# A change to a kernel

A Trainium2 kernel in raw Bass. Each change is traced through the code before it is run; then its result is given, and at the end why.

## The inputs

From the reference program:

~~~python
D_MODEL = 1024
BATCH = 1
SEQ = 256
DEPTH = 2
CTX_LEN = 256
GRID_W = 64
EPS = 1e-6
MLA_HEADS = 4
MLA_Q_RANK = 256
MLA_KV_RANK = 128
MLA_NOPE = 64
MLA_ROPE = 32
MLA_V = 64
ROPE_BASE = 10000.0
Q_BLOCK = 128
NA_HEADS = 4
NA_DIM = 64
NA_KR = 8
NA_KC = 16
ML_HEADS = 4
ML_QK = 64
ML_V = 128
ML_CHUNK = 128
N_EXPERTS = 16
D_EXPERT = 1024
EC_FACTOR = 2
MLA_W = MLA_HEADS * MLA_V
NA_W = NA_HEADS * NA_DIM
ML_W = ML_HEADS * ML_V
IN_SIZES = (MLA_Q_RANK, MLA_KV_RANK, MLA_ROPE,
            NA_W, NA_W, NA_W,
            ML_HEADS * ML_QK, ML_HEADS * ML_QK, ML_W, ML_W, 4 * ML_HEADS,
            3 * D_MODEL)
D_IN = sum(IN_SIZES)
kernel_name = 'hybrid_mla_natten_mlstm_ecmoe_diffusion'
_drawn_inputs = setup_inputs
def setup_inputs(seed: int = 0) -> dict:
    key = jax.random.key(seed)
    ks = iter(jax.random.split(key, 32))
    nrm = lambda shape, scale: jax.random.normal(next(ks), shape, jnp.float32) * scale
    L, D = DEPTH, D_MODEL
    f_bias = jnp.linspace(3.0, 6.0, ML_HEADS)
    gate_base = jnp.concatenate([jnp.zeros(ML_HEADS), f_bias, jnp.zeros(ML_HEADS), f_bias])
    return {
        'x': nrm((BATCH, SEQ, D), 1.0),
        'c': nrm((BATCH, D), 1.0),
        'ctx': nrm((BATCH, CTX_LEN, D), 1.0),
        'c_ctx': nrm((D,), 1.0),
        'w_mod': nrm((L, D, 6 * D), 0.5 * D ** -0.5),
        'b_mod': nrm((L, 6 * D), 0.02),
        'g_pre1': 1.0 + nrm((L, D), 0.02),
        'g_post1': 1.0 + nrm((L, D), 0.02),
        'g_pre2': 1.0 + nrm((L, D), 0.02),
        'g_post2': 1.0 + nrm((L, D), 0.02),
        'w_in': nrm((L, D, D_IN), D ** -0.5),
        'g_q': 1.0 + nrm((L, MLA_Q_RANK), 0.02),
        'g_kv': 1.0 + nrm((L, MLA_KV_RANK), 0.02),
        'w_uq': nrm((L, MLA_Q_RANK, MLA_HEADS, MLA_NOPE + MLA_ROPE), MLA_Q_RANK ** -0.5),
        'w_ukv': nrm((L, MLA_KV_RANK, MLA_HEADS, MLA_NOPE + MLA_V), MLA_KV_RANK ** -0.5),
        'rpb': nrm((L, NA_HEADS, 2 * NA_KR - 1, 2 * NA_KC - 1), 0.1),
        'b_ml_gates': gate_base + nrm((L, 4 * ML_HEADS), 0.1),
        'g_ml': 1.0 + nrm((L, ML_W), 0.02),
        'w_br_mla': nrm((L, MLA_W, D), MLA_W ** -0.5),
        'w_br_na': nrm((L, NA_W, D), NA_W ** -0.5),
        'w_br_ml': nrm((L, ML_W, D), ML_W ** -0.5),
        'w_out': nrm((L, D, D), D ** -0.5),
        'w_router': nrm((L, D, N_EXPERTS), D ** -0.5),
        'w_e1': nrm((L, N_EXPERTS, D, D_EXPERT), D ** -0.5),
        'w_e3': nrm((L, N_EXPERTS, D, D_EXPERT), D ** -0.5),
        'w_e2': nrm((L, N_EXPERTS, D_EXPERT, D), D_EXPERT ** -0.5),
    }
def setup_inputs(seed=0):
    import zlib
    import numpy as np
    out = dict(_drawn_inputs(seed))
    spreads = {}
    factors = {'g_post2': 3.091, 'g_q': 7.716, 'g_kv': 2.715, 'rpb': 5.281}
    for name, (base, spread) in spreads.items():
        noise = np.random.default_rng([zlib.crc32(name.encode()), seed]).standard_normal(out[name].shape)
        drawn = base * np.exp(spread * noise) if base else spread * noise
        out[name] = jnp.asarray(drawn.astype(out[name].dtype))
    for name, factor in factors.items():
        out[name] = (out[name] * factor).astype(out[name].dtype)
    return out
~~~

## The kernel

This version passes the check below. Parts that the changes do not touch are left out, as marked.

~~~python
from contextlib import ExitStack
import numpy as np
import concourse.bass as bass
from concourse import mybir
F32 = mybir.dt.float32
ALU = mybir.AluOpType
ACT = mybir.ActivationFunctionType
AX = mybir.AxisListType
P = 128
D = 1024
KD = D // P
CTX = 256
SEQ = 256
T = CTX + SEQ
EPS = 1e-6
NEG = -1e30
GRID_W = 64
HEADS = 4
# ... lines 19 to 21 left out
QK = NOPE + ROPE
NA_KR, NA_KC = 8, 16
RPB_R, RPB_C = 2 * NA_KR - 1, 2 * NA_KC - 1
ML_V = 128
# ... lines 26 to 32 stand in the diff
C_MQ, C_MK, C_MV, C_MO, C_MG, C_BG = 1184, 1440, 1696, 2208, 2720, 2736
MOD_GROUPS = [(l, g) for l in range(2) for g in range(3)]
def rope_table():
    t = np.arange(SEQ)
# ... lines 37 to 43 left out
class Layer:
    def __init__(self, n):
# ... lines 46 to 49 left out
        self.tq = slice(self.t0, T)
        self.nt = len(self.chunks)
        self.ns = len(self.streams)
        self.units = [(kind, 2 * hp + i, t) for kind in ("mla", "na") for hp in range(HEADS // 2) for t in self.chunks
# ... lines 54 to 57 left out
        self.NW = D // self.NT
UNITS0, PAIRS0 = 32, 8
LAYER0 = dict(
    params_mg=16, params=64, wgp_ready=1, wuqr_ready=1, v_ones=1, rel_loaded=16 * 2 * HEADS, rel_ready=1,
    n1_rstd=4, n1_xn=4, n1_tr=KD, n1_lat=KD, n1_ctx=KD, n2_rstd=4, router_scaled=1, shift_ready=1, xt_lo=4, xt_hi=4, xt_act=4, xt_dve=4,
    abs_f=1, log1p=1, rows_ready=1, rows_tr=1, cols_ready=1, sc_ready=HEADS, e1_ready=4 * PAIRS0,
# ... lines 64 to 70 stand in the diff
    hid_ready=N_EXP, hid_tr=N_EXP, hidT_ready=N_EXP, y_taken=N_EXP,
    scattered=32, ya_added=25, post2_squared=4,
)
def before(name, l):
    return LAYER0[name] * l
# ... lines 76 to 79 left out
def weight_loads(layer):
    loads = [("mod", *MOD_GROUPS[0], k) for k in range(KD)] if layer == 0 else []
    for c, ks in zip((C_MQ, C_MK, C_MV, C_MV + BLK, C_NQ, C_NK, C_NV), FIRST_SUMMED):
# ... lines 83 to 91 left out
    for jp in range(KD // 2):
# ... lines 93 to 102 left out
def ring_loads(layer):
    return [w for w in weight_loads(layer) if w[0] != "branch"]
# ... lines 105 to 123 left out
def pj_index(l, name):
    if l == 0 and name in ("gate_parts", "mq0"):
        return int(name == "gate_parts")
    return l * len(PROJECTIONS) + PROJECTIONS.index(name)
GROUPS = N_EXP // GROUP
EXPERT_LOADS = []
for _e in range(N_EXP + 1):
    if _e < N_EXP:
        EXPERT_LOADS += [(_e, m, q) for m in range(2) for q in range(4)]
    if _e:
        EXPERT_LOADS += [(_e - 1, 2, q) for q in range(4)]
BASE = []
_n = 0
# ... lines 137 to 146 stand in the diff
    for l in range(2):
        spare = [None] * len(ring_loads(l)) + [SPARE[l].get(j) for j in range(len(EXPERT_LOADS))]
        for name in spare:
            slot = name
            if name is None:
                slot, turn = turn % SLOTS, turn + 1
            count[slot] = count.get(slot, 0) + 1
            PREVIOUS.append(last.get(slot))
            last[slot] = len(SLOT_OF)
# ... lines 156 to 161 stand in the diff
    order = [(w, None) for w in weight_loads(l)]
    experts = [(("expert", l, *a), j) for j, a in enumerate(EXPERT_LOADS)]
    def pick(js):
        return [experts[j] for j in js]
# ... lines 166 to 175 stand in the diff
             rpb, b_ml_gates, g_ml, w_br_mla, w_br_na, w_br_ml, w_out, w_router, w_e1, w_e3, w_e2, rope, out):
    with ExitStack() as stack:
        def sb(name, *shape):
            return stack.enter_context(nc.sbuf_tensor(name, [P, *shape], F32))
        sems = {}
        def sem(name):
            if name not in sems:
                sems[name] = stack.enter_context(nc.semaphore(name))
            return sems[name]
# ... lines 185 to 190 stand in the diff
            return rows[:, 2 - 2 * l + (g - 1 if l == 0 else 2 - g), :]
        ident = sb("ident", P)
        ones = sb("ones", P)
        mixer_consts = sb("mixer_consts", 2176)
        mask_f = mixer_consts[:, 0:512]
        mask_b = mixer_consts[:, 512:1152]
        wukv = mixer_consts[:, 1152:1664].rearrange("p (a n) -> p a n", a=2)
        rope_t = mixer_consts[:, 1664:2176].rearrange("p (a n) -> p a n", a=2)
        iota = sb("iota", CAP)
        wuq = sb("wuq", 2, HEADS, QK + ROPE)
        wrt = sb("wrt", KD, 2 * N_EXP)
        sum4 = sb("sum4", ROPE)
        sum4_turned = sb("sum4_turned", ROPE)
        mgw = sb("mgw", KD, 32)
# ... lines 205 to 210 left out
        pick = sb("pick", 2, 32)
# ... lines 212 to 216 left out
        def view(at, *dims):
            n = int(np.prod(dims))
            assert at + n <= ARENA, (at, dims)
            v = arena[:, at:at + n]
            if len(dims) == 1:
                return v
            names = "abcde"[:len(dims)]
            return v.rearrange(f"p ({' '.join(names)}) -> p {' '.join(names)}",
                               **{k: d for k, d in zip(names, dims)})
        hT = view(0, KD, T)
        mT = view(4096, HEADS, T)
# ... lines 228 to 231 left out
        aT = {"mla": view(6144, 2, T), "na": view(7168, 2, T)}
# ... lines 233 to 258 left out
        early = [view(at, T) for at in (10240, 10752, 11264, 11776, 21520, 22032)]
# ... lines 260 to 263 left out
        merged = view(8192, KD, T)
        sg_m = [view(14352 + 512 * b, T) for b in range(3)]
        tmp_m = view(15888, T)
# ... lines 267 to 279 left out
        G2s = [view(8192, 2, D), view(7168, 2, D)]
        junk2 = view(18432, D)
# ... lines 282 to 288 left out
        msk = view(22912, SEQ)
        csum = view(23168, SEQ)
        pmT = view(23424, 2, 32)
        shl = view(23488, 2, N_EXP)
# ... lines 293 to 304 stand in the diff
                       "xst1": view(10240, SLOT), "merged_end": view(10240, SLOT), "gains": view(19968, SLOT)}
        def w_slot(n):
            s = SLOT_OF[n]
            return spare_slots[s] if isinstance(s, str) else ring[:, s, :]
        def landed(n):
            return sem(f"weights_landed_{SLOT_OF[n]}")
        maxima = nc.dram_tensor("maxima", [2, 2 * HEADS, T], F32)
        used = sem("weights_used")
# ... lines 313 to 315 left out
        def _(sp):
            for s, src in ((1, x), (0, ctx)):
                sp.dma_start(X[:, 2 * s:2 * s + 2, :], src.rearrange("a (c p) d -> p (a c) d", p=P)).then_inc(sem("x_loaded"), 16)
            sp.dma_start(vrow[0:8, :], c.rearrange("a (k p) -> (a k) p", p=P)).then_inc(small, 16)
            sp.dma_start(vrow[8:16, :], c_ctx.rearrange("(k p) -> k p", p=P)).then_inc(small, 16)
            sp.dma_start(vrow[16:20, :], g_q.rearrange("l (k p) -> (l k) p", p=P)).then_inc(small, 16)
            sp.dma_start(vrow[20:22, :], g_kv).then_inc(small, 16)
            sp.dma_start(vrow[22:30, :], g_ml.rearrange("l (k p) -> (l k) p", p=P)).then_inc(small, 16)
            sp.dma_start(rope_t[64:96, :, :], rope).then_inc(small, 16)
            def spare_free(l, name):
                if name[:3] == "mix" and name[3:].isdigit():
# ... lines 327 to 332 stand in the diff
                    sp.wait_ge(sem("roped"), before("roped", l) + 1)
                    sp.wait_ge(sem("proj_ready"), pj_index(l, "v3") + 1)
                elif name == "old_rows":
                    sp.wait_ge(sem("mod_tr"), 6)
                elif name == "ya0":
                    if l:
                        sp.wait_ge(sem("merged"), before("merged", l) + KD)
                    else:
                        sp.wait_ge(sem("x_post1"), 2)
                elif name in ("ya1", "gains"):
                    sp.wait_ge(sem("x_post1"), before("x_post1", l) + layers[l].nt)
                elif name == "yg":
                    sp.wait_ge(sem("n2_rstd"), before("n2_rstd", l) + layers[l].nt)
                    sp.wait_ge(sem("mod_summed"), 4)
                elif name == "xst1":
                    sp.wait_ge(sem("logit_parts"), before("logit_parts", l) + 2)
                else:
                    sp.wait_ge(sem("wo_ready"), before("wo_ready", l) + 4 * layers[l].nt)
            def load(n, dst, src):
                if isinstance(SLOT_OF[n], str):
                    spare_free(0 if n < BASE[1] else 1, SLOT_OF[n])
                elif PREVIOUS[n] is not None:
                    sp.wait_ge(used, PREVIOUS[n] + 1)
                sp.dma_start(dst, src).then_inc(landed(n), 16)
            for l in range(2):
                n_ring, n_expert = BASE[l], BASE[l] + len(ring_loads(l))
                for (kind, lw, *a), j in issue_order(l):
                    if kind == "mod4":
                        sp.wait_ge(sem("mg_branch"), 24)
                        if a[0] >= 4:
                            sp.wait_ge(sem("mod_part"), 3 * KD + a[0] - 3)
# ... lines 364 to 368 left out
                    if kind == "branch":
                        jp = a[0]
# ... lines 371 to 373 left out
                            sp.wait_ge(sem("mg_branch"), before("mg_branch", l) + 6 * (jp - 1))
                        cols = slice(jp * BLK, (jp + 1) * BLK)
# ... lines 376 to 380 left out
                    if kind == "max":
                        L, half = layers[l], a[0]
                        if half == 0:
                            sp.wait_ge(sem("rows_ready"), before("rows_ready", l) + 1)
                            for d in range(2):
                                dst = maxima[l].rearrange("(h d) t -> d h t", d=2)[d][:, L.tq]
# ... lines 387 to 409 left out
        def _(pool):
            done = [0]
            def own(ins):
                done[0] += 1
                ins.then_inc(sem("pool_own"), 1)
                pool.wait_ge(sem("pool_own"), done[0])
# ... lines 416 to 427 left out
            def mod_rows_load(o):
# ... lines 429 to 431 left out
                gains = {0: (None, g_pre1), 1: (g_post1, None), 2: (g_pre2, g_post2)}[g]
# ... lines 433 to 449 left out
            def mod_rows(o):
                mod_rows_load(o)
                mod_rows_wait()
# ... lines 453 to 501 left out
            def rope_weights(l):
# ... lines 503 to 507 left out
                pool.nop().then_inc(sem("wuqr_ready"), 1)
# ... lines 509 to 515 left out
            def rel_bias(l):
                pool.wait_ge(sem("sc_ready"), before("sc_ready", l) + HEADS)
                for r in range(2):
                    for h in range(HEADS):
                        at = ((l * HEADS + h) * RPB_R + NA_KR - 1 - 2 - r) * RPB_C + NA_KC - GRID_W
                        src = bass.AP(rpb.tensor, at, [[1, GRID_W], [RPB_C, 6], [1, GRID_W]])
                        pool.dma_start(BT[64 * r:64 * r + 64, h, :, :], src).then_inc(sem("rel_loaded"), 16)
                pool.wait_ge(sem("rel_loaded"), before("rel_loaded", l) + 16 * 2 * HEADS)
                half = NA_KC // 2
# ... lines 525 to 531 left out
                pool.nop().then_inc(sem("rel_ready"), 1)
# ... lines 533 to 540 left out
            gates_weights(0)
            v_ones(0)
            params_mla(0)
            mod_rows(1)
# ... lines 545 to 553 stand in the diff
                for s in layers[l].streams:
                    for kh in range(2):
                        ks = slice(4 * kh, 4 * kh + 4)
                        sc = modT[:, l, SC2 // 2, :, 2 * (SC2 % 2) + kh, s:s + 1]
                        sh = modT[:, l, SH2 // 2, :, 2 * (SH2 % 2) + kh, s:s + 1]
                        own(pool.tensor_tensor(wrs[:, s, ks, :], wrt[:, ks, :], sc.to_broadcast([P, 4, 2 * N_EXP]), ALU.mult))
                        own(pool.tensor_tensor(wsh[:, s, ks, :], wrt[:, ks, 0:N_EXP], sh.to_broadcast([P, 4, N_EXP]), ALU.mult))
                pool.nop().then_inc(sem("router_scaled"), 1)
            for l, L in enumerate(layers):
# ... lines 563 to 570 left out
                for g in range(GROUPS):
# ... lines 572 to 580 left out
                    pool.nop().then_inc(sem("weighted"), 1)
                    if g == 0:
                        pool.wait_ge(used, expert_load(l, 3, 0, 3) + 1 if l else expert_load(l, 2, 0, 3) + 1)
# ... lines 584 to 590 left out
        def _(pe):
            taken = [0]
            def next_slot():
                n = taken[0]
                taken[0] += 1
                pe.wait_ge(landed(n), 16 * USE[n])
                return w_slot(n)
# ... lines 598 to 608 left out
            def mods_done(l, u):
                mods = mods_summed(l, u - 2) + mods_summed(l, u - 1)
                if mods:
                    o, k = mods[-1]
                    pe.wait_ge(sem("mod_part"), KD * (o - 1) + k + 1)
                taken[0] += len(mods)
                return len(mods)
# ... lines 616 to 624 left out
            def merge_mods(l, u):
                if l == 0 and u == 7:
                    mod_turn(1)
                for o, first in SUMMED[l].items():
                    if u == first + KD:
                        mod_sum(o, mod_acc)
                    if u == first + KD + 2:
                        mod_turn(o)
            def mod_turn(o):
                l, g = MOD_GROUPS[o]
                src = mod_tmp[:, :] if g == 0 else gate_row(l, g)
# ... lines 636 to 638 left out
                for b in range(4):
                    cols = slice(128 * b, 128 * b + 128) if g == 0 else paired(b)
# ... lines 641 to 670 left out
                mm.then_inc(sem("proj_ready"), 1)
                slot_done[0] += release
            def blk(w, n=BLK):
                return w[:, 0:KD * n].rearrange("p (k n) -> p k n", k=KD)
# ... lines 675 to 680 left out
            for l, L in enumerate(layers):
                tq = L.tq
# ... lines 683 to 708 left out
                        pe.wait_ge(sem("n1_lat"), k + 1)
                        pe.wait_ge(sem("n1_ctx"), k + 1)
                        mm = pe.matmul(ps[:, PROJECTION_BANK[pj_index(0, "mq0")], :], w[:, k, 0:P], hT[:, k, :],
                                       start=k == 0, stop=k == KD - 1)
                    mm.then_inc(sem("proj_ready"), 1)
# ... lines 714 to 723 left out
                    mm.then_inc(sem("proj_ready"), 1)
# ... lines 725 to 835 left out
                    .then_inc(sem("proj_ready"), 1)
# ... lines 837 to 880 left out
                def turn(i):
                    kind, h, t = L.units[i]
                    nk_ = 4 if t >= 2 else 2
# ... lines 884 to 889 left out
                def values(i):
                    kind, h, t = L.units[i]
                    nk_ = 4 if t >= 2 else 2
# ... lines 893 to 895 left out
                        pe.wait_ge(sem("attn_o"), before("attn_o", l) + i // 2 - 1)
# ... lines 897 to 900 left out
                    mm.then_inc(sem("attn_v"), 1)
                def gate_products(n0, n1):
                    for n in range(n0, n1):
# ... lines 904 to 914 left out
                        if k == KD - 1:
                            mm.then_inc(sem("proj_ready"), 1)
                        if n % (2 * KD) == 0:
                            mm.then_inc(used, 1)
# ... lines 919 to 921 left out
                for i in range(nu + 2):
# ... lines 923 to 928 left out
                    if i < nu:
                        if i < nu // 2:
                            score(i)
                        elif i % 2 == 0:
# ... lines 933 to 935 left out
                    if 1 <= i <= nu:
                        turn(i - 1)
                    if i >= 3 and i % 2:
                        values(i - 3)
# ... lines 940 to 974 stand in the diff
                        for half in range(2):
                            g = si * 2 + half
                            if which == 1 and g >= 2:
                                pe.wait_ge(sem("g1_taken"), before("g1_taken", l) + g - 1)
                            r = 32 * ((2 if which == 2 else 0) + half) + s
                            pe.matmul(ps[:, gate_bank(which, g), :], ident[:, r:r + 1].to_broadcast([P, P]), row,
                                      start=True, stop=True).then_inc(sem(f"g{which}_ready"), 1)
                pe.wait_ge(sem("merged"), before("merged", l) + KD)
                wo = [blk(next_slot()) for nb in range(D // BLK)]
                o = 0
                for t in L.chunks:
                    for nb in range(D // BLK):
# ... lines 987 to 995 left out
                        for k in range(KD):
                            mm = pe.matmul(ps[:, o % 6, 0:BLK], merged[:, k, t * P:(t + 1) * P], wo[nb][:, k, :],
                                           start=k == 0, stop=k == KD - 1)
                            if k == 0 and t == L.chunks[-1] and nb:
                                mm.then_inc(used, 1)
# ... lines 1001 to 1008 left out
                pe.nop().then_inc(used, 1)
# ... lines 1010 to 1102 left out
                def scatter(g):
# ... lines 1104 to 1106 left out
                    for o in range(NB_):
                        si, c2, half = o // 4, (o // 2) % 2, o % 2
# ... lines 1109 to 1112 left out
                def sums_into_banks(os):
                    for o in os:
                        si, c2, half = o // 4, (o // 2) % 2, o % 2
# ... lines 1116 to 1118 left out
                def last_scatter():
                    pe.wait_ge(sem("y_taken"), before("y_taken", l) + N_EXP)
                    pe.wait_ge(sem("y_half"), l + 1)
                    for o in range(NB_):
                        si, c2, half = o // 4, (o // 2) % 2, o % 2
# ... lines 1124 to 1208 left out
        def _(act):
            done = [0]
            def own(ins):
                done[0] += 1
                ins.then_inc(sem("act_own"), 1)
                act.wait_ge(sem("act_own"), done[0])
            def copy(o, i):
                return act.activation(o, i, ACT.Copy)
# ... lines 1217 to 1221 left out
            def mod_cols(o):
                l, g = MOD_GROUPS[o]
                act.wait_ge(sem("mod_tr"), o + 1)
                src = ps[:, 7, :].rearrange("p (b j r) -> p b j r", b=4, r=32)[:, :, :, 0:2]
# ... lines 1226 to 1242 left out
                act.wait_ge(sem("proj_ready"), i + 1)
# ... lines 1244 to 1257 left out
            for l, L in enumerate(layers):
                tq, nt = L.tq, L.nt
# ... lines 1260 to 1272 left out
                            .then_inc(sem("n1_ctx"), 1)
# ... lines 1274 to 1338 left out
                for j, (name, n_) in ((1, ("ckv_sum", P)), (0, ("cq_sum", Q_RANK))):
                    b = bank(l, name)
                    cols = tq if j == 0 else slice(0, T)
# ... lines 1342 to 1361 left out
                def pt_copy(i):
                    n_ = T if L.units[i][2] >= 2 else CTX
                    act.wait_ge(sem("attn_tr"), before("attn_tr", l) + i + 1)
                    if i >= 2:
                        act.wait_ge(sem("attn_v"), before("attn_v", l) + i // 2)
                    copy(PT[i % 2][:, 0:n_], ps[:, 2 + i % 2, 0:n_]).then_inc(sem("attn_pt"), 1)
                nu = len(L.units)
                for i in range(nu + 1):
                    if i < nu:
                        n_ = T if L.units[i][2] >= 2 else CTX
# ... lines 1372 to 1376 left out
                    if i >= 1:
                        pt_copy(i - 1)
                    for f in range(6):
                        if i < nu and gate_step(f, nu) == i:
# ... lines 1381 to 1393 stand in the diff
                        mod_cols(5 if l else 2)
                exp_ln()
                def gate_rows_taken(which, G):
                    for si, s in enumerate(L.streams):
                        for half in range(2):
                            act.wait_ge(sem(f"g{which}_ready"), before(f"g{which}_ready", l) + 2 * si + half + 1)
                            copy(G[:, s, 512 * half:512 * half + 512], ps[:, gate_bank(which, 2 * si + half), :]).then_inc(sem(f"g{which}_taken"), 1)
                def post_stat(which, t, y, junk):
                    own(act.activation(junk, y, ACT.Square, accum_out=stat[:, 40 + t:41 + t]))
                    rstd(stat[:, 40 + t:41 + t], stat[:, 40 + t:41 + t], D).then_inc(sem(f"post{which}_rstd"), 1)
                o = 0
                for j, t in enumerate(L.chunks):
# ... lines 1406 to 1419 left out
                    rstd(stat[:, 40 + t:41 + t], stat[:, 40 + t:41 + t], D).then_inc(sem("post1_rstd"), 1)
# ... lines 1421 to 1424 left out
                def parts_taken(js, n):
                    cols = slice(L.chunks[js[0]] * P, (L.chunks[js[-1]] + 1) * P)
                    act.wait_ge(sem("logit_parts"), before("logit_parts", l) + n)
                    copy(lgT[:, cols], ps[:, parts_bank(L, js[-1]), cols]).then_inc(sem("lgT_ready"), 1)
# ... lines 1429 to 1520 left out
        def _(dve):
            done = [0]
            def own(ins):
                done[0] += 1
                ins.then_inc(sem("dve_own"), 1)
                dve.wait_ge(sem("dve_own"), done[0])
            def mod_row(o):
                l, g = MOD_GROUPS[o]
                dst = mod_tmp[:, :] if g == 0 else gate_row(l, g)
# ... lines 1530 to 1554 left out
            def mod4_part(k):
# ... lines 1556 to 1559 left out
                for j in range(4):
                    cols = slice(512 * j, 512 * j + 512)
# ... lines 1562 to 1582 left out
            for l, L in enumerate(layers):
                tq, nt = L.tq, L.nt
# ... lines 1585 to 1596 left out
                            .then_inc(sem("n1_lat"), 1)
# ... lines 1598 to 1613 left out
                for d in range(2):
                    rows = slice(32 * d, 32 * d + 32)
# ... lines 1616 to 1723 left out
                dve.wait_ge(sem("proj_taken"), pj_index(l, "q3") + 1)
# ... lines 1725 to 1727 left out
                dve.tensor_tensor(ql, ql, qrt[64:96, :, :], ALU.add).then_inc(sem("roped"), 1)
# ... lines 1729 to 1747 left out
                def head(i):
                    kind, h, t = L.units[i]
                    dve.wait_ge(sem("attn_v"), before("attn_v", l) + i // 2 + 1)
                    to, o = aT[kind][:, h // 2, t * P:(t + 1) * P], ps[:, 4 + i // 2 % 2, 0:P]
                    if kind == "na":
                        to, o = turned_rows(to), o.rearrange("p (r c) -> p r c", c=GRID_W)
                    dve.tensor_copy(to, o).then_inc(sem("attn_o"), 1)
                nu = len(L.units)
                for i in range(nu + 3):
                    if 1 <= i <= nu:
                        normalise(i - 1)
                    if i < nu // 2:
                        row_max(i)
                    elif i < nu and i % 2 == 0:
                        row_max(i)
# ... lines 1763 to 1780 stand in the diff
                        else:
# ... lines 1782 to 1789 stand in the diff
                    s = t // 2
                    if t % 2 == 0:
                        dve.wait_ge(sem(f"g{which}_taken"), before(f"g{which}_taken", l) + 2 * L.streams.index(s) + 2)
                    dve.wait_ge(sem(f"post{which}_rstd"), before(f"post{which}_rstd", l) + j + 1)
                    own(dve.scalar_tensor_tensor(out=tmp, in0=Y[:, t, :], scalar=stat[:, 40 + t:41 + t], in1=G[:, s, :],
                                                 op0=ALU.mult, op1=ALU.mult))
                    dve.tensor_tensor(X[:, t, :], X[:, t, :], tmp, ALU.add).then_inc(sem(f"x_post{which}"), 1)
# ... lines 1797 to 1802 left out
                def post1(j, t):
                    s = t // 2
                    if t % 2 == 0:
                        dve.wait_ge(sem("g1_taken"), before("g1_taken", l) + 2 * L.streams.index(s) + 2)
                    for nb in range(4):
                        o = 4 * j + nb
                        cols = slice(nb * BLK, (nb + 1) * BLK)
                        dve.wait_ge(sem("wo_squared"), before("wo_squared", l) + o + 1)
                        if nb == 3 and j == nt - 1:
                            dve.wait_ge(sem("shift_ready"), l + 1)
                            dve.tensor_reduce(shl[:, 0:ns, :], ps[:, 6, 0:P * ns].rearrange("p (s k e) -> p s e k", s=ns, k=KD),
                                              AX.X, ALU.add).then_inc(sem("shift_taken"), 1)
# ... lines 1815 to 1817 left out
                        dve.tensor_tensor(Ym[:, t, cols], ps[:, o % 6, 0:BLK], G1[:, s, cols], ALU.mult).then_inc(sem("wo_taken"), 1)
# ... lines 1819 to 1822 left out
                    if j == nt - 1:
                        dve.scalar_tensor_tensor(out=X[:, t, 0:512], in0=Ym[:, t, 0:512], scalar=stat[:, 40 + t:41 + t],
                                                 in1=X[:, t, 0:512], op0=ALU.mult, op1=ALU.add).then_inc(sem("x_half"), 1)
# ... lines 1826 to 1899 left out
                def scatter_add(g):
                    for o in range(NB_):
                        si, c2, half = o // 4, (o // 2) % 2, o % 2
# ... lines 1903 to 1966 left out
def final_bank(L, o):
    si, c2, half = o // 4, (o // 2) % 2, o % 2
# ... lines 1969 to 1971 left out
def gather_pieces(L, g):
    order = [(b, si) for b in range(2) for si in range(L.ns)] if g == 0 else [(b, si) for si in reversed(range(L.ns)) for b in range(2)]
# ... lines 1974 to 2017 left out
~~~

## The check

Each version is built for the chip and then run in the instruction-level simulator with its race detector on. The run must end, and the outputs must be finite and agree with the reference within bounds. A version can fail by a data race, a semaphore race, a deadlock, NaN or inf, wrong values, a read of memory that it has not written, or a refusal by the build. The simulator fills memory that was never written with NaN and refuses most reads of bytes that still belong to an earlier tile.

## Change 1, to the kernel above

~~~diff
--- before.py
+++ after.py
@@ -26,7 +26,7 @@
 N_EXP = 16
 CAP = 32
 GROUP = P // CAP
-SLOTS = 8
+SLOTS = 7
 SLOT = 2048
 BLK = SLOT // KD
 C_CQ, C_CKV, C_NQ, C_NK, C_NV = 0, 256, 416, 672, 928
@@ -64,7 +64,7 @@
     exp_done=4 * PAIRS0, p_ready=PAIRS0, num_ready=2 * PAIRS0, num_used=2 * PAIRS0, head_rstd=1, hn_ready=1,
     hm_tr=HEADS, mlstm_out=HEADS, hm_taken=HEADS, lowrank_ready=1, roped=1,
     attn_score=UNITS0, attn_max=UNITS0, attn_exp=UNITS0, attn_p=UNITS0, attn_tr=UNITS0, attn_pt=UNITS0,
-    attn_v=UNITS0 // 2, attn_o=UNITS0 // 2, mg_gate=18, mg_sig=24, mg_branch=24, mg_used=24, merged=KD,
+    attn_v=UNITS0 // 2, attn_o=UNITS0 // 2, mg_gate=0, mg_sig=24, mg_branch=24, mg_used=24, merged=KD,
     wo_ready=16, wo_squared=16, wo_taken=16, post1_summed=4, g1_ready=4, g1_taken=4, g2_ready=4, g2_taken=4, post1_rstd=4, post2_rstd=4,
     x_post1=4, x_post2=4, logit_parts=2, lgT_ready=2, logits=2, logits_used=4, lg_shift=1, lg_exp=1, aff_ready=1, affT_tr=1, rank_ready=1, rank_tr=1,
     hot_ready=16, rows_scaled=16, weighted=4, gathered=16, gt_tr=4, gt_ready=4, xs_lat=8, xs_ctx=8, silu=N_EXP,
@@ -137,10 +137,10 @@
 for _l in range(2):
     BASE.append(_n)
     _n += len(ring_loads(_l)) + len(EXPERT_LOADS)
-SPARE = [{2: "mix0", 5: "mix1", 8: "mix2", 11: "mix3", 14: "yg", 17: "xst1", 20: "ya0", 23: "ya1"},
+SPARE = [{2: "mix0", 5: "mix1", 8: "mix2", 11: "mix3", 14: "yg", 17: "xst1", 20: "ya0", 23: "ya1", 26: "held"},
          {2: "ctx_rows", 5: "mixer_consts", 8: "old_rows", 11: "ya0", 14: "mix0", 17: "yg", 20: "mix1", 23: "mix2",
-          26: "mix3", 29: "merged_end", 32: "ya1", 35: "gains"}]
-SPARE_ORDER = [[2, 5, 8, 11, 20], [23, 14, 17], [2, 5, 8, 11], [14, 20, 23, 26], [29, 32, 17, 35]]
+          26: "mix3", 29: "merged_end", 32: "ya1", 35: "gains", 38: "held"}]
+SPARE_ORDER = [[26, 2, 5, 8, 11, 20], [23, 14, 17], [2, 5, 38, 8, 11], [14, 20, 23, 26], [29, 32, 17, 35]]
 SLOT_OF, PREVIOUS, USE = [], [], []
 def _assign_slots():
     turn, last, count = 0, {}, {f"mix{i}": 2 for i in range(4)}
@@ -156,6 +156,13 @@
             SLOT_OF.append(slot)
             USE.append(count[slot])
 _assign_slots()
+PRODUCTS = ("P1", "P2", "P5", "P6", "P3", "P4", "P7")
+def gate_block(n):
+    return BASE[0] + ring_loads(0).index(("in", 0, C_BG + n % 3 * D + (n // 3 + 1) * BLK, BLK))
+def product_banks(n):
+    return (0, 1) if n % 2 == 0 else (2, 5)
+def branch_bank(l, u):
+    return 3 + (u % 3 if l else u % 2)
 def max_load(layer, u):
     return BASE[layer] + ring_loads(layer).index(("max", layer, u // 4))
 def issue_order(l):
@@ -166,10 +173,10 @@
     ring = [e for e in experts if e[1] not in SPARE[l]]
     if l == 0:
         mods = [(("mod4", l, k), None) for k in range(KD)]
-        order += mods[:4] + ring[:4] + mods[4:] + pick(SPARE_ORDER[0]) + ring[4:8] + pick(SPARE_ORDER[1]) + ring[8:]
+        order += mods[:4] + ring[:3] + mods[4:] + pick(SPARE_ORDER[0]) + ring[3:7] + pick(SPARE_ORDER[1]) + ring[7:]
         return order
-    return order[:-4] + pick(SPARE_ORDER[2][:2]) + order[-4:] + pick(SPARE_ORDER[2][2:]) + ring[:4] + pick(SPARE_ORDER[3]) + \
-        ring[4:8] + pick(SPARE_ORDER[4]) + ring[8:]
+    return order[:-4] + pick(SPARE_ORDER[2][:3]) + order[-4:] + pick(SPARE_ORDER[2][3:]) + ring[:3] + pick(SPARE_ORDER[3]) + \
+        ring[3:7] + pick(SPARE_ORDER[4]) + ring[7:]
 def expert_load(l, e, m, q):
     return BASE[l] + len(ring_loads(l)) + EXPERT_LOADS.index((e, m, q))
 def backbone(nc, x, c, ctx, c_ctx, w_mod, b_mod, g_pre1, g_post1, g_pre2, g_post2, w_in, g_q, g_kv, w_uq, w_ukv,
@@ -185,6 +192,7 @@
         layers = [Layer(0), Layer(1)]
         X = sb("X", 4, D)
         ring = sb("ring", SLOTS, SLOT)
+        held = sb("held", SLOT)
         rows = sb("rows", 7, 512)
         mod_tmp, b_row, g_row = (rows[:, i, :] for i in (4, 5, 6))
         def gate_row(l, g):
@@ -293,12 +301,21 @@
         wuq_flat = wuq.rearrange("p k h e -> p (k h e)")
         wrs = wuq_flat[:, 0:512].rearrange("p (s k e) -> p s k e", s=2, k=KD)
         wsh = wuq_flat[:, 512:768].rearrange("p (s k e) -> p s k e", s=2, k=KD)
+        A11, A12, A21, A22 = (hT[:, 4 * kh:4 * kh + 4, CTX * th:CTX * th + CTX] for th in range(2) for kh in range(2))
+        S1, S2, S3 = (v.rearrange("p (k t) -> p k t", k=4) for v in (held[:, 0:1024], held[:, 1024:2048], wuq_flat))
+        S4 = A21
+        T1, T2, T4 = (v.rearrange("p (k n) -> p k n", k=4)
+                      for v in (mixer_consts[:, 1152:1664], view(23040, 512), rows[:, 4, :]))
+        sg_w = [view(14352 + 512 * b, T) for b in range(4)]
+        def quarters(w):
+            v = w.rearrange("p (k n) -> p k n", k=KD)
+            return [v[:, 4 * kh:4 * kh + 4, P * fh:P * fh + P] for kh in range(2) for fh in range(2)]
         ps = stack.enter_context(nc.psum_tensor("ps", [P, 8, 512], F32))
         COL_C, COL_GQ, COL_GKV, COL_GML = 0, 16, 20, 22
         def mod_col(l, vec, k, s):
             return modT[:, l, vec // 2, k % 4, 2 * (vec % 2) + k // 4, s:s + 1]
         SH1, SC1, GT1, SH2, SC2, GT2 = range(6)
-        spare_slots = {**{f"mix{i}": view(SLOT * i, SLOT) for i in range(4)},
+        spare_slots = {"held": held[:, :], **{f"mix{i}": view(SLOT * i, SLOT) for i in range(4)},
                        "ctx_rows": X[:, 0:2, :].rearrange("p a d -> p (a d)"), "mixer_consts": mixer_consts[:, 0:SLOT],
                        "old_rows": rows[:, 2:6, :].rearrange("p a n -> p (a n)"),
                        "ya0": view(14336, SLOT), "ya1": view(16384, SLOT), "yg": view(12288, SLOT),
@@ -327,6 +344,11 @@
                     sp.wait_ge(sem("mg_branch"), before("mg_branch", l) + 24)
                     if l == 0:
                         sp.wait_ge(sem("mod_part"), 3 * KD + 4 + int(name[3:]) + 1)
+                elif name == "held":
+                    if l:
+                        sp.wait_ge(used, expert_load(0, *EXPERT_LOADS[26]) + 1)
+                    else:
+                        sp.wait_ge(sem("mg_branch"), 24)
                 elif name == "ctx_rows":
                     sp.wait_ge(sem("h1_tr"), 2 * 2)
                 elif name == "mixer_consts":
@@ -545,9 +567,44 @@
             rope_weights(0)
             router_load(0)
             rel_bias(0)
-            for o in range(2, 5):
-                mod_rows(o)
+            mod_rows(2)
+            def subtract(o, a, b):
+                return pool.tensor_tensor(o, a, b, ALU.subtract)
+            def token_sums():
+                pool.wait_ge(sem("n1_lat"), KD)
+                pool.wait_ge(sem("n1_ctx"), KD)
+                own(pool.tensor_tensor(S1, A21, A22, ALU.add))
+                own(subtract(S2, S1, A11))
+                pool.wait_ge(sem("proj_ready"), pj_index(0, "q3") + 1)
+                own(subtract(S3, A11, A21))
+                pool.wait_ge(sem("proj_ready"), pj_index(0, "gate5") + 1)
+                own(subtract(S4, A12, S2))
+                pool.nop().then_inc(sem("token_sums"), 1)
+            def weight_sums(n):
+                load = gate_block(n)
+                B11, B12, B21, B22 = quarters(w_slot(load))
+                pool.wait_ge(landed(load), 16 * USE[load])
+                if n:
+                    pool.wait_ge(sem("products"), 7 * (n - 1) + 1 + PRODUCTS.index("P5"))
+                subtract(T1, B12, B11).then_inc(sem("weight_sums"), 1)
+                pool.wait_ge(sem("weight_sums"), 4 * n + 1)
+                if n:
+                    pool.wait_ge(sem("products"), 7 * (n - 1) + 1 + PRODUCTS.index("P6"))
+                subtract(T2, B22, T1).then_inc(sem("weight_sums"), 1)
+                pool.wait_ge(sem("weight_sums"), 4 * n + 2)
+                if n:
+                    pool.wait_ge(sem("products"), 7 * (n - 1) + 1 + PRODUCTS.index("P4"))
+                subtract(T4, B21, T2).then_inc(sem("weight_sums"), 1)
+                subtract(B12, B22, B12).then_inc(sem("weight_sums"), 1)
+            token_sums()
+            pool.wait_ge(sem("attn_v"), UNITS0 // 2)
+            for n in range(9):
+                weight_sums(n)
+                if n == 6:
+                    mod_rows(3)
+            mod_rows(4)
             def router_weights(l):
+                pool.wait_ge(sem("mg_branch"), before("mg_branch", l) + 24)
                 pool.wait_ge(sem("router_loaded"), 64 * (l + 1))
                 pool.wait_ge(sem("mod_col"), 6 if l else 3)
                 pool.wait_ge(sem("proj_ready"), pj_index(l, "q3") + 1)
@@ -940,35 +997,72 @@
                 pe.wait_ge(sem("attn_o"), before("attn_o", l) + nu // 2)
                 pe.wait_ge(sem("proj_taken"), pj[0])
                 pe.nop().then_inc(used, 1)
-                u = 0
+                def branch_product(u, wb):
+                    jp, m, half = u // 6, u // 2 % 3, u % 2
+                    cols = slice(half * P, (half + 1) * P)
+                    k0, src = ((0, aT["mla"]), (2, aT["na"]), (4, mT))[m]
+                    nk_ = 4 if m == 2 else 2
+                    freed = 0
+                    back = 3 if l else 2
+                    if u >= back:
+                        pe.wait_ge(sem("mg_used"), before("mg_used", l) + u - back + 1)
+                    for k in range(nk_):
+                        if k == nk_ - 2 and half:
+                            freed = (1 if jp else 0) + mods_done(l, u)
+                        mm = pe.matmul(ps[:, branch_bank(l, u), tq], wb[:, k0 + k, cols], src[:, k, tq],
+                                       start=k == 0, stop=k == nk_ - 1)
+                        if freed and k == nk_ - 2:
+                            mm.then_inc(used, freed)
+                    mm.then_inc(sem("mg_branch"), 1)
+                    merge_mods(l, u)
+                def seven_products(n, u, w, wb):
+                    assert taken[0] - 1 == gate_block(n)
+                    B11, T3, B21, B22 = quarters(w)
+                    x, y = product_banks(n)
+                    A, B, C, D_ = (ps[:, x, 0:256], ps[:, x, 256:512], ps[:, y, 0:256], ps[:, y, 256:512])
+                    def product(o, wt, at, start):
+                        for k in range(4):
+                            mm = pe.matmul(o, wt[:, k, :], at[:, k, :], start=start and k == 0, stop=k == 3, skip_group_check=True)
+                        mm.then_inc(sem("products"), 1)
+                    if n == 0:
+                        pe.wait_ge(sem("token_sums"), 1)
+                    if n >= 2:
+                        pe.wait_ge(sem("gate_added"), 4 * (n - 1))
+                    product(A, B11, A11, True)
+                    product(B, B21, A12, True)
+                    pe.wait_ge(sem("weight_sums"), 4 * n + 1)
+                    product(C, T1, S1, True)
+                    pe.wait_ge(sem("weight_sums"), 4 * n + 2)
+                    pe.wait_ge(sem("part_copied"), 4 * n + 1)
+                    product(A, T2, S2, False)
+                    pe.wait_ge(sem("part_copied"), 4 * n + 2)
+                    product(C, B22, S4, False)
+                    branch_product(u, wb)
+                    pe.wait_ge(sem("weight_sums"), 4 * n + 3)
+                    product(D_, T4, A22, True)
+                    pe.wait_ge(sem("weight_sums"), 4 * n + 4)
+                    pe.wait_ge(sem("part_copied"), 4 * n + 3)
+                    product(A, T3, S3, False)
+                    branch_product(u + 1, wb)
                 for jp in range(KD // 2):
                     wb = branches[jp % 2]
                     pe.wait_ge(sem(f"branch_landed_{jp % 2}"), 48 * (2 * l + jp // 2 + 1))
                     for m in range(3):
+                        u = 6 * jp + 2 * m
                         if jp:
-                            wg = blk(next_slot())
+                            wg = next_slot()
+                        if jp and l == 0:
+                            seven_products(u // 2 - 3, u, wg, wb)
+                            continue
                         for half in range(2):
-                            if u >= 3:
-                                pe.wait_ge(sem("mg_used"), before("mg_used", l) + u - 2)
-                            cols = slice(half * P, (half + 1) * P)
                             if jp:
+                                if u + half >= 3:
+                                    pe.wait_ge(sem("mg_used"), before("mg_used", l) + u + half - 2)
                                 for k in range(KD):
-                                    mm = pe.matmul(ps[:, u % 3, tq], wg[:, k, cols], hT[:, k, tq],
+                                    mm = pe.matmul(ps[:, (u + half) % 3, tq], blk(wg)[:, k, half * P:(half + 1) * P], hT[:, k, tq],
                                                    start=k == 0, stop=k == KD - 1)
                                 mm.then_inc(sem("mg_gate"), 1)
-                            k0, src = ((0, aT["mla"]), (2, aT["na"]), (4, mT))[m]
-                            nk_ = 4 if m == 2 else 2
-                            freed = 0
-                            for k in range(nk_):
-                                if k == nk_ - 2 and half:
-                                    freed = (1 if jp else 0) + mods_done(l, u)
-                                mm = pe.matmul(ps[:, 3 + u % 3, tq], wb[:, k0 + k, cols], src[:, k, tq],
-                                               start=k == 0, stop=k == nk_ - 1)
-                                if freed and k == nk_ - 2:
-                                    mm.then_inc(used, freed)
-                            mm.then_inc(sem("mg_branch"), 1)
-                            merge_mods(l, u)
-                            u += 1
+                            branch_product(u + half, wb)
                 def spread_gate(which):
                     row = gate_row(l, which)
                     for si, s in enumerate(L.streams):
@@ -1381,13 +1475,35 @@
                             took_plain(early[f][:, tq], bank(l, f"gate{f}")[:, tq])
                 act.wait_ge(sem("attn_o"), before("attn_o", l) + nu // 2)
                 act.wait_ge(sem("proj_taken"), pj[0])
+                def part_copies(n, u):
+                    x, y = product_banks(n)
+                    for i, (name, src, dst) in enumerate((("P1", ps[:, x, 0:256], sg_w[u % 4][:, 0:256]),
+                                                          ("P5", ps[:, y, 0:256], sg_w[(u + 1) % 4][:, 256:512]),
+                                                          ("P6", ps[:, x, 0:256], sg_w[(u + 1) % 4][:, 0:256]),
+                                                          ("P4", ps[:, y, 256:512], sg_w[u % 4][:, 256:512]))):
+                        if i < 2:
+                            act.wait_ge(sem("mg_used"), u - 2 + i)
+                        act.wait_ge(sem("products"), 7 * n + 1 + PRODUCTS.index(name))
+                        copy(dst, src).then_inc(sem("part_copied"), 1)
                 for u in range(24):
-                    if u >= 3:
-                        act.wait_ge(sem("mg_used"), before("mg_used", l) + u - 2)
-                    if u >= 6:
-                        act.wait_ge(sem("mg_gate"), before("mg_gate", l) + u - 5)
-                    src = early[u] if u < 6 else ps[:, u % 3, :]
-                    act.activation(sg_m[u % 3][:, tq], src[:, tq], ACT.Sigmoid).then_inc(sem("mg_sig"), 1)
+                    if l:
+                        if u >= 3:
+                            act.wait_ge(sem("mg_used"), before("mg_used", l) + u - 2)
+                        if u >= 6:
+                            act.wait_ge(sem("mg_gate"), before("mg_gate", l) + u - 5)
+                        src = early[u] if u < 6 else ps[:, u % 3, :]
+                        dst = sg_m[u % 3]
+                    elif u < 6:
+                        if u >= 4:
+                            act.wait_ge(sem("mg_used"), u - 2)
+                        src, dst = early[u], sg_w[u % 4]
+                    else:
+                        n = (u - 6) // 2
+                        if u % 2 == 0:
+                            part_copies(n, u)
+                            act.wait_ge(sem("gate_added"), 4 * n + 4)
+                        src = dst = sg_w[u % 4]
+                    act.activation(dst[:, tq], src[:, tq], ACT.Sigmoid).then_inc(sem("mg_sig"), 1)
                     if l == 0 and u == 8:
                         mod_cols(1)
                     if u == 17:
@@ -1763,18 +1879,38 @@
                         row_max(i + 1)
                     if i >= 4 and i % 2 == 0:
                         head(i - 4)
-                for u in range(24):
+                def gate_add(o, a, b):
+                    dve.tensor_tensor(o, a, b, ALU.add).then_inc(sem("gate_added"), 1)
+                def gate_sums_early(n, u):
+                    x, y = product_banks(n)
+                    s0, s1 = sg_w[u % 4], sg_w[(u + 1) % 4]
+                    dve.wait_ge(sem("part_copied"), 4 * n + 1)
+                    dve.wait_ge(sem("products"), 7 * n + 1 + PRODUCTS.index("P2"))
+                    gate_add(s0[:, 0:256], ps[:, x, 256:512], s0[:, 0:256])
+                def gate_sums(n, u):
+                    x, y = product_banks(n)
+                    s0, s1 = sg_w[u % 4], sg_w[(u + 1) % 4]
+                    dve.wait_ge(sem("part_copied"), 4 * n + 3)
+                    dve.wait_ge(sem("products"), 7 * n + 1 + PRODUCTS.index("P3"))
+                    gate_add(s1[:, 0:256], ps[:, y, 0:256], s1[:, 0:256])
+                    dve.wait_ge(sem("products"), 7 * n + 1 + PRODUCTS.index("P7"))
+                    gate_add(s1[:, 256:512], ps[:, x, 0:256], s1[:, 256:512])
+                    dve.wait_ge(sem("part_copied"), 4 * n + 4)
+                    gate_add(s0[:, 256:512], ps[:, x, 0:256], s0[:, 256:512])
+                def gated(u):
                     jp, m, half = u // 6, (u // 2) % 3, u % 2
                     dst = merged[:, 2 * jp + half, tq]
+                    sg = sg_m[u % 3] if l else sg_w[u % 4]
+                    prod = tmp_m if l else sg
                     dve.wait_ge(sem("mg_sig"), before("mg_sig", l) + u + 1)
                     dve.wait_ge(sem("mg_branch"), before("mg_branch", l) + u + 1)
+                    branch = ps[:, branch_bank(l, u), tq]
                     if m == 0:
-                        dve.tensor_tensor(dst, sg_m[u % 3][:, tq], ps[:, 3 + u % 3, tq], ALU.mult).then_inc(sem("mg_used"), 1)
+                        dve.tensor_tensor(dst, sg[:, tq], branch, ALU.mult).then_inc(sem("mg_used"), 1)
                     else:
-                        dve.tensor_tensor(tmp_m[:, tq], sg_m[u % 3][:, tq], ps[:, 3 + u % 3, tq], ALU.mult)\
-                            .then_inc(sem("mg_used"), 1)
+                        dve.tensor_tensor(prod[:, tq], sg[:, tq], branch, ALU.mult).then_inc(sem("mg_used"), 1)
                         dve.wait_ge(sem("mg_used"), before("mg_used", l) + u + 1)
-                        ins = dve.tensor_tensor(dst, dst, tmp_m[:, tq], ALU.add)
+                        ins = dve.tensor_tensor(dst, dst, prod[:, tq], ALU.add)
                         if m == 2:
                             ins.then_inc(sem("merged"), 1)
                             dve.wait_ge(sem("merged"), before("merged", l) + 2 * jp + half + 1)
@@ -1782,8 +1918,22 @@
                             own(ins)
                     if u == 15:
                         mod_row(5 if l else 2)
+                def mods(u):
                     for o, k in mods_summed(l, u):
                         mod_part(o, k)
+                for u in range(0, 24, 2):
+                    if l or u < 6:
+                        for v in (u, u + 1):
+                            gated(v)
+                            mods(v)
+                        continue
+                    n = (u - 6) // 2
+                    gate_sums_early(n, u)
+                    mods(u)
+                    gate_sums(n, u)
+                    gated(u)
+                    gated(u + 1)
+                    mods(u + 1)
                 if l == 0:
                     mod_row(3)
                 def post(which, j, t, Y, G, tmp):
~~~

### Trace

1. Hunks in order.
- `SLOTS` 8 to 7; `mg_gate` base 18 to 0.
- Spare slot "held" for expert load 26 (layer 0) and 38 (layer 1); issue order adjusted.
- Helpers `gate_block`, `product_banks` (0,1 or 2,5), `branch_bank` (layer 0: 3 or 4).
- New tensor `held`; views A, S1..S4, T1, T2, T4, `sg_w`, `quarters`.
- `spare_free("held")`.
- Pool: `token_sums`, `weight_sums`, moved `mod_rows(3)`, `(4)`, new wait in `router_weights`.
- PE: `branch_product`, `seven_products`.
- ACT: `part_copies`, sigmoid loop.
- DVE: `gate_sums_early`, `gate_sums`, `gated`, `mods`.

2. Space: the ring loses 2048 floats and `held` adds 2048; the total is unchanged. `mg_gate` is now incremented only in layer 1, so base 0 with waits `u - 5` agrees.

3. Algebra, writing Pk as in `PRODUCTS`. P1 = B11·A11, P2 = B21·A12, P5 = T1·S1, P6 = T2·S2, P3 = B22·S4, P4 = T4·A22, P7 = T3·S3. Output s0 low = P1+P2, correct directly. s0 high = P4 + (P1+P6+P7). With T4 = B21−T2, the A22 terms give B21−T2+T2 = B21. The A21 terms give T2−T3 = (B22−B12+B11)−(B22−B12) = B11. The A11 terms give B11−T2+T3 = 0. Correct. s1 low = (P1+P6)+(P5+P3), s1 high = P5+(P1+P6+P7), the Winograd forms. The scheme requires region A to accumulate P1, P6, P7.

4. Written-bits. `product(A, B11, A11, True)` writes columns 0:256 of bank x. Next, `product(B, B21, A12, True)` writes columns 256:512 of the same bank x, with `start` at k == 0. The Trainium skill, "PSUM — Partial Sum Buffer", states that a first matmul clears the bits of the whole 2 KiB bank on the quadrants written, and that a later matmul without the flag overwrites where the bit is clear. Both outputs span 128 partitions. So after P2 the bits of A are clear, and `product(A, T2, S2, False)` overwrites at k = 0. A then holds P6, not P1+P6. Is it restored elsewhere? The P6 copy goes to s1 low, and P1 went only to s0 low. So s1 low = P6+P5+P3, s1 high and s0 high also lack P1. In bank y, `product(D_, ..., True)` comes after C is complete (P3), so C's data stays. `skip_group_check=True` is passed on every product. Three quarters of each gate block are finite but wrong, for every n.

5. Bank x collisions, n = 0, bank 0. ACT copies P1 after `products` ≥ 1: `act.wait_ge(sem("products"), 7 * n + 1 + PRODUCTS.index(name))`. PE issues P2 into the same bank right after P1, with no wait between them. So ACT reads `ps[:, 0, 0:256]` while PE may write `ps[:, 0, 256:512]`. The same page states that two engines on one bank and quadrant collide even at disjoint columns, and that guarding must go by bank. Nothing orders this pair: ACT's other wait is `mg_used` ≥ 4, which comes from `gated(3)`, before P1. This is an unordered bank conflict, met at the first block.

6. More of that kind. `gate_sums_early` reads B in bank x after `part_copied` 1 and `products` 2. PE's P6 writes A in bank x after `weight_sums` 2 and `part_copied` 1, never waiting on `gate_added` 4n+1. Unordered. In bank y, DVE reads C after `products` 5 (P3), and PE writes D_ (P4) after `branch_product(u)` and `weight_sums` 3. For n = 0, the branch wait is `mg_used` ≥ 5, unrelated to that read. Unordered again. ACT's P4 copy of D_ and DVE's read of C share bank y with no order either.

7. Deadlock, n = 0, u = 6. ACT waits `mg_used` 4 and 5. `gated(4)` needs `mg_branch` 5, from jp = 0, already issued. PE P6 waits `part_copied` 1, P3 waits 2; ACT supplies them after P1 and P5. `branch_product(6)` waits `mg_used` 5 and `branch_product(7)` waits 6, both from `gated(4)`, `gated(5)`, which precede the block on DVE. ACT then waits `gate_added` 4, which needs `part_copied` 4 and `products` 7. No cycle. For n = 8, u = 22: the waits include `mg_used` 20, 21, `gate_added` 28, `products` up to 63, `weight_sums` up to 36, all reachable. Pool for block n waits on products of n−1 only. The `mods` and `mod_rows(3)` dependencies lie in lines left out.

8. Bank reuse across blocks. Block n ≥ 2 waits `gate_added` ≥ 4(n−1), all four adds of block n−2; the last add follows `part_copied` 4, so ACT's reads are covered. Branch banks 3, 4 are reused two back, with `mg_used` ≥ u−1, which is `gated(u−2)`. Closed.

9. `sg_w` reuse. For u = 4, ACT writes `sg_w[0]` after `mg_used` 2; `gated(0)` has m = 0 and a single read. For u = 5, `sg_w[1]` after 3, likewise. For n = 1, u = 8: the copy into `sg_w[0]` waits `mg_used` ≥ 6. `gated(4)` has a second read of `prod`, followed by a DVE self-wait on `merged` before `gated(5)` increments to 6; ordered. The second copy, into `sg_w[1]`, waits 7, from `gated(6)`, after `gated(5)`'s self-wait. Ordered. `sg_w[3]` is at 15888, `tmp_m`, unused in layer 0 now.

10. Pool operands are all SBUF, legal. T1 is rewritten after P5 of the previous block, T2 after P6, T4 after P4. `subtract(B12, B22, B12)` follows the completed T1 read of B12. The last two subtracts share `weight_sums` without a wait between them, and PE waits 4n+3 for T4; that is a possible semaphore race, later than step 5. T4 lies in `rows[:, 4]`, `mod_tmp`; `mod_turn(1)` at u == 7 reads a gate row for g = 1, and some other users of `mod_tmp` are left out. S4 overwrites A21 after `gate5` is ready; some other readers of `hT` are left out.

11. "held": layer 0 loads after `mg_branch` 24, which follows all products reading S1, S2. Layer 1 waits for `used` past expert load 26. The ring releases at `freed` come after P7 in `branch_product(u + 1)`.

12. Weighing. The wrong sums of step 4 are certain but show only at the final comparison. The bank conflict of step 5 arises at the first block, before P6, and is unordered on every schedule, with three further cases in step 6. The check counts a PSUM bank conflict as a data race, so the run is expected to stop there; should the detector look only at bytes, wrong values would follow.

Verdict before the run: it fails with a data race (chance of passing: 6 in 100).

### Result

The version failed with a data race.

~~~text
PsumBankConflict: PSUM bank conflict (core 0): Activation READ(ps) and the earlier PE WRITE(ps) both use PSUM bank 0, partitions 0-31, and nothing orders them: the earlier instruction is PE instruction #745 and engine Activation is only synchronized with PE instructions through #741.
Prior Instruction I-2564 :  PE Matmult out=[dt.float32@ps_set+256:[[4096, 128], [1, 256]]] in=[dt.float32@arena_set+3584:[[23568, 128], [1, 256]], dt.float32@ring_set+9984:[[14336, 128], [1, 128]]] start_tensor_calc=False stop_tensor_calc=True tile_size=(128, 128) tile_position=(0, 0)  update:S[products]++1
Current Instruction I-8272 : ACT Activation wait:S[products]>=1 out=[dt.float32@arena_set+15376:[[23568, 128], [1, 256]]] in=[dt.float32@ps_set:[[4096, 128], [1, 256]], 0, 1, 0] func=ActivationFunctionType.Copy  update:S[part_copied]++1
~~~

## Trying a fix

Step 5 found this: PE #745 is P2's last matmul, writing bank 0 columns 256:512, while ACT's copy of P1 waits only `products` ≥ 1, reached by #741. Step 6 names the sibling pairs and step 4 the cleared bits; the patch covers all three.

~~~diff
--- before.py
+++ after.py
@@ -1030,9 +1030,10 @@
                         pe.wait_ge(sem("gate_added"), 4 * (n - 1))
                     product(A, B11, A11, True)
-                    product(B, B21, A12, True)
+                    product(B, B21, A12, False)
                     pe.wait_ge(sem("weight_sums"), 4 * n + 1)
                     product(C, T1, S1, True)
                     pe.wait_ge(sem("weight_sums"), 4 * n + 2)
                     pe.wait_ge(sem("part_copied"), 4 * n + 1)
+                    pe.wait_ge(sem("gate_added"), 4 * n + 1)
                     product(A, T2, S2, False)
                     pe.wait_ge(sem("part_copied"), 4 * n + 2)
@@ -1478,5 +1479,5 @@
                 def part_copies(n, u):
                     x, y = product_banks(n)
-                    for i, (name, src, dst) in enumerate((("P1", ps[:, x, 0:256], sg_w[u % 4][:, 0:256]),
+                    for i, (name, src, dst) in enumerate((("P2", ps[:, x, 0:256], sg_w[u % 4][:, 0:256]),
                                                           ("P5", ps[:, y, 0:256], sg_w[(u + 1) % 4][:, 256:512]),
                                                           ("P6", ps[:, x, 0:256], sg_w[(u + 1) % 4][:, 0:256]),
@@ -1891,5 +1892,5 @@
                     x, y = product_banks(n)
                     s0, s1 = sg_w[u % 4], sg_w[(u + 1) % 4]
-                    dve.wait_ge(sem("part_copied"), 4 * n + 3)
+                    dve.wait_ge(sem("part_copied"), 4 * n + 4)
                     dve.wait_ge(sem("products"), 7 * n + 1 + PRODUCTS.index("P3"))
                     gate_add(s1[:, 0:256], ps[:, y, 0:256], s1[:, 0:256])
~~~

The P1 copy follows P2, P6 follows the early add, and the DVE read of C follows P4 and its ACT copy, so each bank has one user at a time. P2 without `start` overwrites bits that P1 cleared and keeps P1's own. The new PE wait needs only `part_copied` 4n+1 and earlier DVE work, so no cycle shows. Left-out users of `hT` and of the overlaid scratch remain the main risk. Chance of passing: 77 in 100.

The patched version passed the check.

The pass confirms the three added orders and the `start` change together; no hunk was run alone, and the patched version was not run on a chip. It cures the fault and keeps the seven products in their two banks. It gives up the overlap of P2 with the P1 copy, of P6 with the early add, and of P4 and its copy with the DVE read of C. The later wait for `part_copied` 4n + 4 is now redundant. One sentence of the try is loose: P2 without `start` does not overwrite bits; it overwrites the data of columns 256:512, whose bits P1 cleared, and leaves set the bits of P1's own columns.

## Why change 1 failed

The rule is from the Trainium skill, "PSUM — Partial Sum Buffer": two engines on one bank and quadrant at the same time collide even at disjoint columns. A chip would be harmed wherever the two accesses overlap in time: a collision error, and mostly wrong data for the reader. Before the change a gate product had the whole bank `u % 3`; ACT read it only after `mg_gate`, and PE rewrote it only after `mg_used`.

The trace in hindsight. Step 5 decided it and named the reported pair. The faults of steps 4 and 6 were not run to failure; the patched version removes them with P2's `start` and the added or raised waits. Step 10's "possible semaphore race" on `weight_sums` stands unchanged in the patched version and did not trip the checker: the fourth increment, which the wait for 4n+3 does not count, is safe if it is ordered after the third. Steps 7 and 10 rested on left-out lines (`mods`, `mod_tmp`, readers of `hT`).

To carry over. When a change packs two matmul outputs into halves of one PSUM bank, check that every ACT or DVE access to either half is ordered against PE's writes and against the other engine's accesses anywhere in the same bank and quadrant, and that a `start` on one half does not fall inside the other half's accumulation.
